# A change to a kernel

A Trainium2 kernel in raw Bass for eight cores. Each change is traced through the code before it is run; then its result is given, and at the end why.

## The inputs

From the reference program:

~~~python
D_MODEL = 1024
BATCH = 8
SEQ = 4096
DEPTH = 1
HEAD_DIM = 64
MIX_WIDTH = D_MODEL
ATTN_WIDTH = 3 * MIX_WIDTH // 4
N_ATTN_HEADS = ATTN_WIDTH // HEAD_DIM
CONV_WIDTH = MIX_WIDTH - ATTN_WIDTH
CONV_KERNEL = 31
DILATION_PATTERNS = ((128, 1), (512, 4), (2048, 16))
ROPE_DIM = HEAD_DIM // 4
ROPE_THETA = 500000.0
D_FF = 2816
FFN_CONV_KERNEL = 3
IN_PROJ_WIDTH = 3 * ATTN_WIDTH + 2 * CONV_WIDTH
DEEPNORM_ALPHA = (2.0 * DEPTH) ** 0.25
DEEPNORM_BETA = (8.0 * DEPTH) ** -0.25
LN_EPS = 1e-5
def setup_inputs(seed: int = 0) -> dict:
    key = jax.random.key(seed)
    ks = jax.random.split(key, 20)
    f32 = jnp.float32
    def nrm(k, shape, scale):
        return jax.random.normal(k, shape, f32) * scale
    x = jax.random.normal(ks[0], (BATCH, SEQ, D_MODEL), f32)
    positions = jnp.broadcast_to(jnp.arange(SEQ, dtype=jnp.int32)[None, :], (BATCH, SEQ))
    return {
        "x": x,
        "positions": positions,
        "w_in": nrm(ks[1], (DEPTH, D_MODEL, IN_PROJ_WIDTH), D_MODEL ** -0.5),
        "b_glu": nrm(ks[2], (DEPTH, 2 * CONV_WIDTH), 0.02),
        "conv_w": nrm(ks[3], (DEPTH, CONV_KERNEL, CONV_WIDTH), CONV_KERNEL ** -0.5),
        "conv_b": nrm(ks[4], (DEPTH, CONV_WIDTH), 0.02),
        "conv_ln_g": 1.0 + nrm(ks[5], (DEPTH, CONV_WIDTH), 0.02),
        "conv_ln_b": nrm(ks[6], (DEPTH, CONV_WIDTH), 0.02),
        "w_out": nrm(ks[7], (DEPTH, MIX_WIDTH, D_MODEL), DEEPNORM_BETA * MIX_WIDTH ** -0.5),
        "ln1_g": 1.0 + nrm(ks[8], (DEPTH, D_MODEL), 0.02),
        "ln1_b": nrm(ks[9], (DEPTH, D_MODEL), 0.02),
        "w_ffn_in": nrm(ks[10], (DEPTH, D_MODEL, 2 * D_FF), D_MODEL ** -0.5),
        "ffn_conv_w": nrm(ks[11], (DEPTH, FFN_CONV_KERNEL, D_FF), FFN_CONV_KERNEL ** -0.5),
        "ffn_conv_b": nrm(ks[12], (DEPTH, D_FF), 0.02),
        "w_ffn_out": nrm(ks[13], (DEPTH, D_FF, D_MODEL), DEEPNORM_BETA * D_FF ** -0.5),
        "ln2_g": 1.0 + nrm(ks[14], (DEPTH, D_MODEL), 0.02),
        "ln2_b": nrm(ks[15], (DEPTH, D_MODEL), 0.02),
    }
~~~

## The kernel

This version passes the check below. Parts that the changes do not touch are left out, as marked.

~~~python
import contextlib
import numpy as np
import concourse.bass as bass
import concourse.mybir as mybir
from concourse.bass_utils import run_bass_kernel_spmd
F32 = mybir.dt.float32
BF16 = mybir.dt.bfloat16
I32 = mybir.dt.int32
ALU = mybir.AluOpType
AF = mybir.ActivationFunctionType
S = 4096
D = 1024
NT = S // 128
IPW = 2816
DFF = 2816
NFC = DFF // 128
ALPHA = float(2.0 ** 0.25)
EPS = 1e-5
PI = float(np.pi)
INVF = [float(v) for v in np.power(np.float32(500000.0), -np.arange(8, dtype=np.float32) / np.float32(8)).astype(np.float32)]
PPW = 160
def AP(t, off, dims):
    return bass.AP(t, off, [list(d) for d in dims])
def attention_steps():
    steps = []
    for hp in range(6):
# ... lines 27 to 39 left out
PREFILL = 6
RATE = 1.17
def fused_schedule(steps):
# ... lines 43 to 45 left out
        for T in range(32 * p, 32 * p + 32):
# ... lines 47 to 49 left out
        atoms.append(("TT", 32 * p + 31))
    for tg in range(8):
        atoms += [("CV", (2 * tg + cc, part)) for cc in range(2) for part in range(4)] + [("CM", tg), ("CQ", tg)]
    seq = [("ldhp", 0), ("ldv16", 0)] + [("ldv", (0, i)) for i in range(4)]
    said = set()
    later = []
    turns = []
    wait_phase = []
    def say(ev):
        seq.append(ev)
        said.add(ev)
    def may(a):
        kind, x = a
        if kind in ("QK", "VV", "TT", "CM", "CQ") or x[1] == 0:
# ... lines 64 to 75 left out
        kind, x = a
# ... lines 77 to 84 left out
        if kind in ("QK", "VV", "TT"):
# ... lines 86 to 98 left out
                          [5, ("c5", 2 * x + 1)], [5, ("c6", 2 * x)], [6, ("c6", 2 * x + 1)]])
    def due():
        for it in later:
            it[0] -= 1
        for it in [it for it in later if it[0] <= 0]:
            later.remove(it)
            say(it[1])
        for p, ev in list(wait_phase):
            if p == 0 or ("qst", 8 * p + 7) in said:
                wait_phase.remove((p, ev))
                say(ev)
    credit = 0.0
    for _ in range(PREFILL * 2):
        due()
        for _ in range(2):
            if atoms and atoms[0][1] < 32 + PREFILL and may(atoms[0]):
                emit(atoms.pop(0))
    K = len(steps)
    wfi = 0
    say(("S", 0))
    for k in range(K + 3):
# ... lines 120 to 124 left out
        if 0 <= v < K and steps[v]["kind"] != 16:
            say(("V", v))
            s = steps[v]
            if s["kind"] == 4:
# ... lines 129 to 131 left out
                if s["h2"]:
                    later.append([2, ("ms", u // 2)])
                    nx = s["hp"] + 1
                    if nx < 6:
                        if s["w"] == 1:
                            wait_phase += [(nx // 2, ("ldhp", nx)), (nx // 2, ("ldv16", nx))]
                        for i in range(4):
                            if s["w"] == min(2 * i + 2, 7):
                                wait_phase.append((nx // 2, ("ldv", (nx, i))))
        due()
        if k % 6 == 5 and wfi < 44:
# ... lines 143 to 161 left out
    def out_tile(j):
        return [("A", (j, 0)), ("E", ("A", j, 0)), ("A", (j, 1)), ("E", ("A", j, 1))]
    for s in range(8):
        if s < 5:
            sch += out_tile(s) + [("S", ("A", s))]
# ... lines 167 to 197 left out
def build():
    nc = bass.Bass("TRN2", target_bir_lowering=False)
    def dram(name, shape, dt, kind):
        return nc.dram_tensor(name, shape, dt, kind=kind)
# ... lines 202 to 210 left out
    QTd = dram("QTd", [6, 128, S], BF16, "Internal")
    KTd = dram("KTd", [6, 128, S], BF16, "Internal")
    Vd = dram("Vd", [6, S, 192], BF16, "Internal")
# ... lines 214 to 218 left out
    NK = len(steps)
    seq = fused_schedule(steps)
    sched = mlp_schedule()
    with contextlib.ExitStack() as st:
        def sb(stack, name, shape, dt):
            return stack.enter_context(nc.sbuf_tensor(name, shape, dt))
        def sem(name):
            return st.enter_context(nc.semaphore(name))
        def sems(name, n):
            return [sem("%s%d" % (name, i)) for i in range(n)]
        ps = st.enter_context(nc.psum_tensor("ps", [128, 4096], F32))
        psb = ps.bitcast(BF16)
        def bank(b, n=512):
            return ps[:, b * 512: b * 512 + n]
        def bank16(b, n):
            return psb[:, b * 1024: b * 1024 + n]
# ... lines 235 to 238 left out
        mbase = sb(st, "s_mbase", [128, 256], BF16)
        m1 = sb(st, "s_m1", [128, 1024], BF16)
        m4 = sb(st, "s_m4", [128, 1024], BF16)
# ... lines 242 to 244 left out
        with contextlib.ExitStack() as su:
# ... lines 246 to 257 left out
            winf = sb(su, "p_winf", [128, 8, 768], BF16)
            xs = [sb(su, "p_xs%d" % i, [128, 8, 128], BF16) for i in range(4)]
            qk = [sb(su, "p_qk%d" % i, [128, 512], BF16) for i in range(2)]
            vt = [sb(su, "p_vt%d" % i, [128, 2, 192], BF16) for i in range(2)]
            qs = [sb(su, "p_qs%d" % i, [128, 4, 512], BF16) for i in range(2)]
            ra = [sb(su, "p_ra%d" % i, [128, 8, 16], F32) for i in range(2)]
            rb = [sb(su, "p_rb%d" % i, [128, 8, 16], F32) for i in range(2)]
# ... lines 265 to 274 left out
                xb = [sb(sa, "a_xb%d" % i, [128, D], BF16) for i in range(2)]
                xT = [sb(sa, "a_xT%d" % i, [128, 4, 8, 128], BF16) for i in range(2)]
                sgt = [sb(sa, "a_sg%d" % i, [128, 512], F32) for i in range(2)]
            qt = [sb(su, "c_qt%d" % i, [128, S], BF16) for i in range(2)]
            kt = [sb(su, "c_kt%d" % i, [128, S], BF16) for i in range(2)]
            v1 = sb(su, "c_v1", [128, 32, 192], BF16)
            v4 = sb(su, "c_v4", [128, 8, 4, 192], BF16)
# ... lines 282 to 303 left out
        l_pp, l_bc, l_pos = sem("l_pp"), sem("l_bc"), sem("l_pos")
        l_win, l_winc, l_wf = sems("l_win", 8), sems("l_winc", 8), sems("l_wf", 8)
        l_wout, l_wfo = sems("l_wout", 8), sems("l_wfo", 8)
        l_xf, l_xst, l_xs, l_vst, l_qst = sems("l_xf", 4), sems("l_xst", 2), sems("l_xs", 4), sems("l_vst", 2), sems("l_qst", 2)
        l_cost = sems("l_cost", 2)
        l_q, l_k, l_mst = sems("l_q", 2), sems("l_k", 2), sems("l_mst", 2)
        l_v1, l_v4, l_v16 = sems("l_v1_", 4), sems("l_v4_", 4), sems("l_v16_", 2)
        l_wfis = sems("l_wfis", 4)
        l_mx, l_xr, l_x1r, l_yst = sems("l_mx", 3), sems("l_xr", 2), sems("l_x1r", 2), sems("l_yst", 4)
        l_wb = sems("l_wb", 3)
        c_pool, c_mask, c_dg, c_rope, c_sin = [sem("c_" + n) for n in ("pool", "mask", "dg", "rope", "sin")]
# ... lines 315 to 317 left out
        b_cv, b_cva, b_sq, b_mean, b_msq, b_m2 = [sem("b_" + n) for n in ("cv", "cva", "sq", "mean", "msq", "m2")]
        b_var, b_rstd, b_n1, b_nx, b_e, b_co = [sem("b_" + n) for n in ("var", "rstd", "n1", "nx", "e", "co")]
        t_S, t_exp, t_mkP, t_mkD, t_pv = [sem("t_" + n) for n in ("S", "exp", "mkP", "mkD", "pv")]
        t_ln, t_rden, t_fin = [sem("t_" + n) for n in ("ln", "rden", "fin")]
        d_mf, d_ev, d_ssq, d_st, d_n, d_x1b, d_xh = [sem("d_" + n) for n in ("mf", "ev", "ssq", "st", "n", "x1b", "xh")]
        d_st0 = sem("d_st0")
        d_hg, d_hu, d_e2, d_e3, d_e4, d_e5, d_e6 = [sem("d_" + n) for n in ("hg", "hu", "e2", "e3", "e4", "e5", "e6")]
        N_POOLC = 17
        on_pool = [k % 3 == 0 for k in range(NK)]
        mkP_no, mkD_no, pv_no, ring_no = [], [], [], []
        nP = nD = nV = 0
# ... lines 329 to 338 left out
        index = {}
# ... lines 340 to 342 left out
        for T in range(32):
# ... lines 344 to 355 left out
        for kind, j in sched:
# ... lines 357 to 360 left out
        def ring_bank(r):
            return 6 + r % 2
# ... lines 363 to 404 left out
        def pe_vv(e, T):
            wait_turn(e, ("VV", T))
            for dc in range(8):
                i = e.matmul(bank(turn_bank[("VV", T)], 256), lhsT=xT[T // 4 % 2][:, T % 4, dc, :] if T < 32 else xs[T % 4][:, dc, :],
                             rhs=(win0 if T < 32 else winf)[:, dc, 512:768], start=(dc == 0), stop=(dc == 7))
            i.then_inc(a_pj, 1)
        def pe_tt(e, T):
            wait_turn(e, ("TT", T))
            e.wait_ge(a_rot, T + 1)
            for c in range(4):
                i = e.transpose(out=bank16(turn_bank[("TT", T)], 512)[:, c * 128:(c + 1) * 128],
                                in_=qk[T % 2][:, c * 128:(c + 1) * 128], identity=ident[:])
            i.then_inc(a_qktr, 1)
        def pe_front(e):
            def xtr(T):
                e.wait_ge(a_cast, T + 1)
                if T >= 2:
                    e.wait_ge(a_xev, T - 1)
                for dc in range(8):
                    i = e.transpose(out=bank16(3 + T % 2, 1024)[:, dc * 128:(dc + 1) * 128], in_=xb[T % 2][:, dc * 128:(dc + 1) * 128],
                                    identity=ident[:])
                i.then_inc(a_xtr, 1)
# ... lines 427 to 455 left out
        def wait_front(e):
            e.wait_ge(a_cvv, 16)
            e.wait_ge(a_sig, 16)
            e.wait_ge(a_u, 16)
            e.wait_ge(a_qkev, 32)
            for s_ in l_xst:
                e.wait_ge(s_, 16 * 4)
        def pe_fused(e):
            e.wait_ge(a_sig, 16)
            e.wait_ge(a_u, 16)
            for kind, x in seq:
                if kind == "S":
                    s = steps[x]
                    hp, lo, d = s["hp"], s["h2"] * 64, s["kind"]
                    if x == 0:
                        wait_front(e)
                    if x == index[(16, hp, 0, 0)]:
                        e.wait_ge(l_q[hp % 2], 16 * (hp // 2 + 1))
                        e.wait_ge(l_k[hp % 2], 16 * (hp // 2 + 1))
                    if x >= 2:
                        e.wait_ge(t_exp, x - 1)
                    o = (x % 2) * 1024
                    for (r, t, qlo, qhi, col) in s["pieces"]:
                        i = e.matmul(ps[:, o + col: o + col + qhi - qlo],
                                     lhsT=AP(kt[hp % 2], lo * S + r + d * 128 * t, [[S, 64], [d, 128]]),
                                     rhs=AP(qt[hp % 2], lo * S + r + d * qlo, [[S, 64], [d, qhi - qlo]]), start=True, stop=True)
                    i.then_inc(t_S, 1)
                elif kind == "V":
                    s = steps[x]
# ... lines 485 to 500 left out
                    if d == 1:
                        if u >= 2:
                            e.wait_ge(t_fin, u - 1)
                        for n, (r, t, qlo, qhi, col) in enumerate(s["pieces"]):
                            i = e.matmul(ps[:, o + qlo - 512 * w: o + qhi - 512 * w], lhsT=v1[:, t, vsl], rhs=p[:, col: col + qhi - qlo],
                                         start=(n == 0), stop=True, skip_group_check=True)
                        if w == 0:
                            last = index[(16, hp, h2, 7)]
                            e.wait_ge(t_mkP, mkP_no[last])
# ... lines 510 to 512 left out
                        for r in range(16):
                            for t in range(2):
                                if 2 * t <= w <= 5 + 2 * t:
                                    c = r * 384 + 192 * t + 32 * w - 64 * t
                                    i = e.matmul(AP(ps, o + r, [[4096, 128], [16, 32]]), lhsT=v16[hp % 2][:, t, r, vsl],
                                                 rhs=pt16[h2][:, c: c + 32], start=False, stop=True, skip_group_check=True)
                    else:
                        for (r, t, qlo, qhi, col) in s["pieces"]:
                            i = e.matmul(AP(ps, o + r + 4 * (qlo - 128 * w), [[4096, 128], [4, qhi - qlo]]), lhsT=v4[:, t, r, vsl],
                                         rhs=p[:, col: col + qhi - qlo], start=False, stop=True, skip_group_check=True)
                    i.then_inc(t_pv, 1)
                elif kind == "QK":
# ... lines 525 to 553 left out
        def wait_fused(e):
            e.wait_ge(t_pv, nV)
            e.wait_ge(t_fin, 96)
            e.wait_ge(t_mkP, nP)
            e.wait_ge(t_mkD, nD)
            e.wait_ge(b_msq, 8)
            e.wait_ge(b_co, 16)
            for s_ in l_mst:
                e.wait_ge(s_, 16 * 24)
            for s_ in l_cost:
                e.wait_ge(s_, 16 * 8)
# ... lines 565 to 619 left out
        def act_qk(e, T):
            e.wait_ge(a_pj, 2 * T + 1)
            if T >= 2:
                e.wait_ge(a_qktr, T - 1)
            e.activation(out=qk[T % 2][:], in_=bank(turn_bank[("QK", T)]), func=AF.Copy).then_inc(a_cp, 1)
        def act_front(e):
            def cast(T):
                e.wait_ge(l_xf[T % 4], 16 * (T // 4 + 1))
                if T >= 2:
                    e.wait_ge(a_xtr, T - 1)
                e.activation(out=xb[T % 2][:], in_=xf[T % 4][:], func=AF.Copy).then_inc(a_cast, 1)
# ... lines 631 to 648 left out
        def chunk_of(k):
            s = steps[k]
            o = (k % 2) * 1024
            if s["kind"] == 16:
                p = pt16[s["h2"]][:, s["rp"] * 768: s["rp"] * 768 + 768].rearrange("p (a b) -> p a b", b=384)
                return AP(ps, o, [[4096, 128], [512, 2], [1, 384]]), p, m16[:].rearrange("p (a b) -> p a b", b=384)
            p = pt[ring_no[k] % 4]
            first, last = s["w"] == 0, s["w"] == 7
            if s["kind"] == 1:
                a, b = (64 if first else 0), (960 if last else 1024)
                return ps[:, o + a: o + b], p[:, a:b], m1[:, a:b]
            a, b = (64 if first else 0), (192 if last else 256)
            return (AP(ps, o + a, [[4096, 128], [256, 4], [1, b - a]]), p[:].rearrange("p (r c) -> p r c", c=256)[:, :, a:b],
                    m4[:].rearrange("p (r c) -> p r c", c=256)[:, :, a:b])
        def act_fused(e):
            for kind, x in seq:
# ... lines 665 to 673 left out
                elif kind == "L":
                    hp, w, h2 = x // 16, x // 2 % 8, x % 2
                    num, den = (slice(0, 64), slice(64, 128)) if h2 == 0 else (slice(64, 128), slice(0, 64))
                    r_ = rd[x // 2 % 2]
                    e.wait_ge(t_pv, pv_no[index[(4, hp, h2, w)]])
                    if x >= 4:
                        e.wait_ge(t_fin, x - 3)
                    e.activation(out=r_[num, :], in_=bank(4 + x % 2)[den, :], func=AF.Ln).then_inc(t_ln, 1)
                    e.wait_ge(t_ln, x + 1)
                    e.activation(out=r_[num, :], in_=r_[num, :], func=AF.Exp, scale=-1.0).then_inc(t_rden, 1)
                elif kind == "qk":
                    act_qk(e, x)
                elif kind == "cv":
                    tg, cc = divmod(x, 2)
                    e.wait_ge(b_cv, x + 1)
                    if x == 0:
                        e.wait_ge(a_qkev, 96)
                        for s_ in l_vst:
                            e.wait_ge(s_, 16 * 48)
                        for s_ in l_qst:
                            e.wait_ge(s_, 32 * 12)
                    if x >= 4:
                        e.wait_ge(b_n1, x - 3)
# ... lines 697 to 721 left out
            def silu(n):
                e.wait_ge(d_e4, n + 1)
                if n >= 2:
                    e.wait_ge(d_e6, n - 1)
                e.activation(out=ss[n % 2][:], in_=tt_[n % 3][:].rearrange("p a b -> p (a b)"), func=AF.Silu).then_inc(d_e5, 1)
# ... lines 727 to 753 left out
        def ln_ev(j):
            return ring[("A" if j[0] == "A" else "O", (j[1], 1))]
        def dve_rope(e):
            n = 0
            def step(i):
                i.then_inc(c_rope, 1)
# ... lines 760 to 796 left out
        ROPE_TO_SIN = 9 + NT + 11
        def dve_rot(e, T):
            tt, o = T % 32, turn_bank[("QK", T)] * 512
            a, b = ra[T % 2], rb[T % 2]
            def pv3(lo, n):
                return AP(ps, o + lo, [[4096, 128], [64, 8], [1, n]])
            def csb(off, n):
                return AP(cs, tt * 32 + off, [[NT * 32, 128], [0, 8], [1, n]])
            e.wait_ge(a_cp, T + 1)
            if T >= 2:
                e.wait_ge(a_rot, T - 1)
            e.tensor_tensor(out=a[:], in0=pv3(0, 16), in1=csb(0, 16), op=ALU.mult)
            e.tensor_tensor(out=b[:, :, 0:8], in0=pv3(8, 8), in1=csb(16, 8), op=ALU.mult)
            e.tensor_tensor(out=b[:, :, 8:16], in0=pv3(0, 8), in1=csb(24, 8), op=ALU.mult).then_inc(a_rp, 1)
            e.wait_ge(a_rp, T + 1)
            e.tensor_tensor(out=AP(qk[T % 2], 0, [[512, 128], [64, 8], [1, 16]]), in0=a[:], in1=b[:], op=ALU.add).then_inc(a_rot, 1)
        def dve_vv(e, T):
            e.wait_ge(a_pj, 2 * T + 2)
            if T >= 2:
                e.wait_ge(l_vst[T % 2], 16 * (T // 2))
            e.tensor_copy(out=AP(vt[T % 2], 0, [[384, 128], [192, 2], [128, 2], [1, 64]]),
                          in_=bank(turn_bank[("VV", T)], 256).rearrange("p (a b c) -> p a b c", b=2, c=64)).then_inc(a_vev, 1)
        def dve_tt(e, T):
            g = T // 4
            e.wait_ge(a_qktr, T + 1)
            if T % 4 == 0 and g >= 2:
                e.wait_ge(l_qst[g % 2], 32 * (g // 2))
            e.tensor_copy(out=qs[g % 2][:, :, (T % 4) * 128:(T % 4 + 1) * 128],
                          in_=bank16(turn_bank[("TT", T)], 512).rearrange("p (c t) -> p c t", t=128)).then_inc(a_qkev, 1)
        def dve_front(e):
            def xev(T):
                g = T // 4
                e.wait_ge(a_xtr, T + 1)
                if T % 4 == 0 and g >= 2:
                    e.wait_ge(a_cvv, 2 * (g - 1))
                    e.wait_ge(l_xst[g % 2], 16 * (g // 2))
                e.tensor_copy(out=xT[g % 2][:, T % 4].rearrange("p c t -> p (c t)"), in_=bank16(3 + T % 2, 1024)).then_inc(a_xev, 1)
# ... lines 834 to 836 left out
            for T in range(32):
# ... lines 838 to 845 left out
                if T % 4 == 3:
                    g = T // 4
                    for cc in range(2):
# ... lines 849 to 851 left out
                        e.scalar_tensor_tensor(out=uTb[:, cc, 16 + g * 512: 16 + (g + 1) * 512], in0=bank(7), scalar=pp[:, 68 + cc:69 + cc],
                                               in1=sgt[n % 2][:], op0=ALU.add, op1=ALU.mult).then_inc(a_u, 1)
            dve_tt(e, 31)
        def dve_fused(e):
            e.wait_ge(c_mask, 16)
            for kind, x in seq:
                if kind == "X" and not on_pool[x]:
                    _, p, m = chunk_of(x)
                    e.wait_ge(t_exp, x + 1)
                    e.tensor_tensor(out=p, in0=p, in1=m, op=ALU.mult).then_inc(t_mkD, 1)
                elif kind == "M":
                    num = slice(0, 64) if x % 2 == 0 else slice(64, 128)
                    e.wait_ge(t_rden, x + 1)
                    if x >= 4:
                        e.wait_ge(l_mst[x // 2 % 2], 16 * (x // 4))
                    e.tensor_tensor(out=ms[x // 2 % 2][num, :], in0=bank(4 + x % 2)[num, :], in1=rd[x // 2 % 2][num, :],
                                    op=ALU.mult).then_inc(t_fin, 1)
                elif kind == "qk":
                    dve_rot(e, x)
                elif kind == "vv":
                    dve_vv(e, x)
                elif kind == "tt":
                    dve_tt(e, x)
                elif kind == "c2":
                    e.wait_ge(b_msq, x + 1)
                    e.wait_ge(b_m2, x + 1)
                    if x:
                        e.wait_ge(b_nx, 6 * x)
                    e.tensor_tensor(out=rstd[:], in0=bank(turn_bank[("CQ", x)]), in1=m2[:], op=ALU.subtract).then_inc(b_var, 1)
                    for cc in range(2):
                        e.tensor_tensor(out=cn[cc][:], in0=cva[(2 * x + cc) % 4][:], in1=bank(turn_bank[("CM", x)]),
                                        op=ALU.subtract).then_inc(b_n1, 1)
                elif kind == "c4":
                    tg, cc = divmod(x, 2)
                    e.wait_ge(b_rstd, 2 * tg + 2)
                    e.wait_ge(b_n1, x + 1)
                    e.tensor_tensor(out=cn[cc][:], in0=cn[cc][:], in1=rstd[:], op=ALU.mult).then_inc(b_nx, 1)
                    e.wait_ge(b_nx, 3 * x + 1)
                    if x >= 2:
                        e.wait_ge(b_co, x - 1)
                    e.tensor_scalar(out=cx[cc][:], in0=cn[cc][:], scalar1=pp[:, 64 + cc:65 + cc], scalar2=pp[:, 66 + cc:67 + cc],
                                    op0=ALU.mult, op1=ALU.add).then_inc(b_nx, 1)
                    e.wait_ge(b_nx, 3 * x + 2)
                    e.tensor_scalar_max(out=ce[cc][:], in0=cx[cc][:], scalar1=-60.0).then_inc(b_nx, 1)
                elif kind == "c6":
                    e.wait_ge(b_e, 3 * x + 3)
                    if x >= 2:
                        e.wait_ge(l_cost[x % 2], 16 * (x // 2))
                    e.tensor_tensor(out=co[x % 2][:], in0=cx[x % 2][:], in1=ce[x % 2][:], op=ALU.mult).then_inc(b_co, 1)
# ... lines 901 to 903 left out
            def gated(n):
                e.wait_ge(d_e5, n + 1)
                e.wait_ge(d_hu, n + 1)
                e.tensor_tensor(out=aT[:, n % NFC, :], in0=bank(4 + n % 2), in1=ss[n % 2][:], op=ALU.mult).then_inc(d_e6, 1)
# ... lines 908 to 959 left out
        def load_win(e, dst, p, sems_):
            for dc in range(8):
                src = win_d.ap()[dc * 128:(dc + 1) * 128, 0:2304].rearrange("p (a b c) -> p a b c", a=3, b=3)[:, :, p, :]
                e.dma_start(out=dst[:, dc, 0:768].rearrange("p (a c) -> p a c", a=3), in_=src).then_inc(sems_[dc], 16)
        def pool_front(e):
            e.memset(ident[:], 0.0).then_inc(c_pool, 1)
            e.wait_ge(c_pool, 1)
            e.affine_select(out=ident[:], in_=ident[:], compare_op=ALU.not_equal, fill=1.0, base=0, pattern=[[-1, 128]],
                            channel_multiplier=1).then_inc(c_pool, 1)
            load_win(e, win0, 0, l_win)
            for t in vt:
                e.memset(t[:], 1.0).then_inc(c_pool, 1)
            for dc in range(8):
                e.dma_start(out=win0[:, dc, 768:1280], in_=win_d.ap()[dc * 128:(dc + 1) * 128, 2304:2816]).then_inc(l_winc[dc], 16)
            e.memset(uTb[:], 0.0).then_inc(c_pool, 1)
            e.memset(onesf[:], 1.0 / 256.0).then_inc(c_pool, 1)
            e.memset(epsT[:], EPS).then_inc(c_pool, 1)
            e.memset(oneT[:], 1.0).then_inc(c_pool, 1)
            e.memset(mbase[:], 1.0).then_inc(c_pool, 1)
            e.wait_ge(c_pool, 9)
            e.affine_select(out=mbase[:], in_=mbase[:], compare_op=ALU.is_ge, fill=0.0, base=0, pattern=[[1, 256]],
                            channel_multiplier=-1).then_inc(c_pool, 1)
            e.wait_ge(c_pool, 10)
            e.affine_select(out=mbase[:], in_=mbase[:], compare_op=ALU.is_ge, fill=0.0, base=128, pattern=[[-1, 256]],
                            channel_multiplier=1).then_inc(c_pool, 1)
            e.wait_ge(c_pool, 11)
            col = 0
            for (j0, n) in ((192, 64), (64, 192), (0, 256), (0, 256), (0, 192), (0, 64)):
                e.tensor_copy(out=m1[:, col:col + n], in_=mbase[:, j0:j0 + n]).then_inc(c_pool, 1)
                col += n
            for (c0, j0, n) in ((0, 192, 64), (64, 64, 128), (192, 0, 64)):
                for r in range(4):
                    e.tensor_copy(out=m4[:, 256 * r + c0: 256 * r + c0 + n], in_=mbase[:, j0:j0 + n]).then_inc(c_mask, 1)
            for r in range(2):
                e.tensor_copy(out=m16[:, 384 * r: 384 * r + 192], in_=mbase[:, 64:256]).then_inc(c_mask, 1)
                e.tensor_copy(out=m16[:, 384 * r + 192: 384 * r + 384], in_=mbase[:, 0:192]).then_inc(c_mask, 1)
            load_win(e, winf, 1, l_wf)
            e.wait_ge(l_pp, 16)
            for cc in range(2):
                for j in range(31):
                    e.tensor_scalar_mul(out=dg[:, cc, j, :], in0=ident[:], scalar1=pp[:, cc * 31 + j: cc * 31 + j + 1]).then_inc(c_dg, 1)
        def pool_fused(e):
            todo = [(c, half) for c in range(NFC) for half in range(2)]
            e.wait_ge(c_mask, 16)
            e.wait_ge(c_pool, N_POOLC)
            for kind, x in seq:
                if kind == "X" and on_pool[x]:
                    _, p, m = chunk_of(x)
                    e.wait_ge(t_exp, x + 1)
                    e.tensor_tensor(out=p, in0=p, in1=m, op=ALU.mult).then_inc(t_mkP, 1)
                elif kind == "wfi":
                    c, half = todo[x]
                    src = wfi_d.ap()[:, half * DFF + c * 128: half * DFF + (c + 1) * 128].rearrange("(dc p) f -> p dc f", p=128)
                    dst = wfis_d.ap()[c].rearrange("p (dc f) -> p dc f", f=256)[:, :, half * 128:(half + 1) * 128]
                    e.dma_start(out=dst, in_=src).then_inc(l_wfis[c % 4], 16)
                elif kind == "wf2":
                    e.wait_ge(a_pj, 128)
                    load_win(e, winf, 2, l_wf)
            e.wait_ge(b_cv, 16)
            for dc in range(8):
                e.dma_start(out=wout_b[:, dc, :], in_=wout_d.ap()[dc * 128:(dc + 1) * 128, :]).then_inc(l_wout[dc], 16)
        def pool_mlp(e):
            wait_fused(e)
# ... lines 1023 to 1067 left out
        def sp_front(e):
            def load_x(T):
                if T >= 4:
                    e.wait_ge(a_cast, T - 3)
                e.dma_start(out=xf[T % 4][:], in_=x_d.ap()[T * 128:(T + 1) * 128, :]).then_inc(l_xf[T % 4], 16)
            load_x(0)
            load_x(1)
            e.dma_start(out=pos_i[:], in_=pos_d.ap()).then_inc(l_pos, 16)
            e.dma_start(out=pp[:], in_=pp_d.ap()).then_inc(l_pp, 16)
            load_x(2)
            load_x(3)
            for T in range(32):
                if T + 4 < 32:
                    load_x(T + 4)
                if T % 4 == 3:
                    g = T // 4
                    e.wait_ge(a_xev, T + 1)
                    e.dma_start(out=xTd.ap()[4 * g:4 * g + 4].rearrange("k p c -> p k c"),
                                in_=xT[g % 2][:].rearrange("p k c t -> p k (c t)")).then_inc(l_xst[g % 2], 16)
                store_v(e, T)
                if T % 4 == 0 and T:
# ... lines 1089 to 1092 left out
        def load_xs(e, T):
            if T == 32:
                for s_ in l_xst:
                    e.wait_ge(s_, 16 * 4)
            if T >= 36:
                e.wait_ge(a_pj, 2 * (T - 4) + 2)
            e.dma_start(out=xs[T % 4][:].rearrange("p c t -> p (c t)"), in_=xTd.ap()[T % 32]).then_inc(l_xs[T % 4], 16)
        def store_v(e, T):
            p, tt = divmod(T, 32)
            e.wait_ge(a_vev, T + 1)
            e.dma_start(out=Vd.ap()[2 * p:2 * p + 2, tt * 128:(tt + 1) * 128, :].rearrange("h t c -> t h c"), in_=vt[T % 2][:]).then_inc(l_vst[T % 2], 16)
        def store_qk(e, g):
            p, sg = divmod(g, 8)
            e.wait_ge(a_qkev, 4 * g + 4)
            for half, dst in ((0, QTd), (1, KTd)):
                e.dma_start(out=dst.ap()[2 * p:2 * p + 2, :, sg * 512:(sg + 1) * 512].rearrange("c p t -> p c t"),
                            in_=qs[g % 2][:, 2 * half:2 * half + 2, :]).then_inc(l_qst[g % 2], 16)
        def sp_fused(e):
            wait_front(e)
            for kind, x in seq:
                if kind == "ldhp":
                    p = x // 2
                    for s_ in l_qst:
                        e.wait_ge(s_, 32 * 4 * (p + 1))
                    for s_ in l_vst:
                        e.wait_ge(s_, 16 * 16 * (p + 1))
                    if x >= 2:
                        e.wait_ge(t_S, index[(4, x - 2, 1, 7)] + 1)
                    e.dma_start(out=qt[x % 2][:], in_=QTd.ap()[x]).then_inc(l_q[x % 2], 16)
                    e.dma_start(out=kt[x % 2][:], in_=KTd.ap()[x]).then_inc(l_k[x % 2], 16)
                elif kind == "ldv16":
                    if x >= 2:
                        e.wait_ge(t_pv, pv_no[index[(4, x - 2, 1, 7)]])
                    for t in range(2):
                        src = Vd.ap()[x, t * 2048:(t + 1) * 2048, :].rearrange("(p r) c -> p (r c)", r=16)
                        e.dma_start(out=v16[x % 2][:, t].rearrange("p r c -> p (r c)"), in_=src).then_inc(l_v16[x % 2], 16)
                elif kind == "ldv":
                    hp, i = x
                    if hp:
                        e.wait_ge(t_pv, pv_no[index[(4, hp - 1, 1, min(2 * i + 2, 7))]])
                    src = Vd.ap()[hp, i * 1024:(i + 1) * 1024, :].rearrange("(t p) c -> p t c", p=128)
                    e.dma_start(out=v1[:, 8 * i:8 * i + 8, :], in_=src).then_inc(l_v1[i], 16)
                    for t in (2 * i, 2 * i + 1):
                        src = Vd.ap()[hp, t * 512:(t + 1) * 512, :].rearrange("(p r) c -> p (r c)", r=4)
                        e.dma_start(out=v4[:, t].rearrange("p r c -> p (r c)"), in_=src).then_inc(l_v4[i], 16)
                elif kind == "ldx":
                    if x >= 36:
                        load_xs(e, x)
                elif kind == "vst":
                    store_v(e, x)
                elif kind == "qst":
                    store_qk(e, x)
                elif kind == "ms":
                    hp, w = divmod(x, 8)
                    e.wait_ge(t_fin, 2 * x + 2)
                    e.dma_start(out=mixTd.ap()[hp, :, w * 512:(w + 1) * 512], in_=ms[x % 2][:]).then_inc(l_mst[x % 2], 16)
                elif kind == "c6":
                    e.wait_ge(b_co, x + 1)
                    e.dma_start(out=mixTd.ap()[6 + x % 2, :, (x // 2) * 512:(x // 2 + 1) * 512], in_=co[x % 2][:]).then_inc(l_cost[x % 2], 16)
            e.wait_ge(b_cv, 16)
            e.dma_start(out=bcv[:], in_=bc_d.ap().partition_broadcast(128)).then_inc(l_bc, 16)
# ... lines 1154 to 1157 left out
            def load_a(j):
                if j >= 3:
                    e.wait_ge(d_mf, ring[("A", (j - 3, 1))] + 1)
                e.dma_start(out=mx[j % 3][:], in_=mixTd.ap()[:, :, j * 128:(j + 1) * 128].rearrange("c p t -> p c t")).then_inc(l_mx[j % 3], 16)
                if j >= 2:
                    e.wait_ge(d_ev, ring[("A", (j - 2, 1))] + 1)
                e.dma_start(out=xr[j % 2][:], in_=x_d.ap()[j * 128:(j + 1) * 128, :]).then_inc(l_xr[j % 2], 16)
            def load_res(tt):
                if tt >= 2:
                    e.wait_ge(d_ev, ring[("O", (tt - 2, 1))] + 1)
                li = ln_no[("A", tt)]
                e.wait_ge(l_yst[li % 4], 16 * (li // 4 + 1))
                e.dma_start(out=x1r[tt % 2][:], in_=x1d.ap()[tt * 128:(tt + 1) * 128, :]).then_inc(l_x1r[tt % 2], 16)
# ... lines 1171 to 1186 left out
            def _(e):
                pe_front(e)
                pe_fused(e)
                pe_mlp(e)
            @block.scalar
            def _(e):
                act_front(e)
                act_fused(e)
                act_mlp(e)
            @block.vector
            def _(e):
                dve_rope(e)
                dve_front(e)
                dve_fused(e)
                dve_mlp(e)
            @block.gpsimd
            def _(e):
                pool_front(e)
                pool_fused(e)
                pool_mlp(e)
            @block.sync
            def _(e):
                sp_front(e)
                sp_fused(e)
                sp_mlp(e)
    return nc
_NC_CACHE = {}
# ... lines 1214 to 1248 left out
def kernel(**inputs):
    if "nc" not in _NC_CACHE:
        _NC_CACHE["nc"] = build()
    nc = _NC_CACHE["nc"]
    maps = make_in_maps(inputs, 8)
    res = run_bass_kernel_spmd(nc, maps, core_ids=list(range(8)))
    return np.stack([np.asarray(r["out"], np.float32) for r in res.results], axis=0)
~~~

## The check

Each version is built for the chip and then run in the instruction-level simulator with its race detector on. The run must end, and the outputs must be finite and agree with the reference within bounds. A version can fail by a data race, a semaphore race, a deadlock, NaN or inf, wrong values, a read of memory that it has not written, or a refusal by the build. The simulator fills memory that was never written with NaN and refuses most reads of bytes that still belong to an earlier tile.

## Change 1, to the kernel above

~~~diff
--- before.py
+++ after.py
@@ -50,11 +50,15 @@
         atoms.append(("TT", 32 * p + 31))
     for tg in range(8):
         atoms += [("CV", (2 * tg + cc, part)) for cc in range(2) for part in range(4)] + [("CM", tg), ("CQ", tg)]
-    seq = [("ldhp", 0), ("ldv16", 0)] + [("ldv", (0, i)) for i in range(4)]
+    seq = []
     said = set()
     later = []
     turns = []
     wait_phase = []
+    def load_pair(hp):
+        for n in range(4):
+            later.extend([[n + 1, ("ldq", 4 * hp + n)], [n + 4, ("pm", 4 * hp + n)]])
+        later.append([5, ("ldv16", hp)])
     def say(ev):
         seq.append(ev)
         said.add(ev)
@@ -99,15 +103,20 @@
                           [5, ("c5", 2 * x + 1)], [5, ("c6", 2 * x)], [6, ("c6", 2 * x + 1)]])
     def due():
         for it in later:
-            it[0] -= 1
+            it[0] = it[0] - 1
         for it in [it for it in later if it[0] <= 0]:
             later.remove(it)
             say(it[1])
         for p, ev in list(wait_phase):
             if p == 0 or ("qst", 8 * p + 7) in said:
                 wait_phase.remove((p, ev))
-                say(ev)
+                if ev[0] == "pair":
+                    load_pair(ev[1])
+                else:
+                    say(ev)
     credit = 0.0
+    load_pair(0)
+    later.extend([[5, ("ldv", (0, i))] for i in range(4)])
     for _ in range(PREFILL * 2):
         due()
         for _ in range(2):
@@ -134,7 +143,7 @@
                     nx = s["hp"] + 1
                     if nx < 6:
                         if s["w"] == 1:
-                            wait_phase += [(nx // 2, ("ldhp", nx)), (nx // 2, ("ldv16", nx))]
+                            wait_phase.append((nx // 2, ("pair", nx)))
                         for i in range(4):
                             if s["w"] == min(2 * i + 2, 7):
                                 wait_phase.append((nx // 2, ("ldv", (nx, i))))
@@ -258,7 +267,7 @@
             winf = sb(su, "p_winf", [128, 8, 768], BF16)
             xs = [sb(su, "p_xs%d" % i, [128, 8, 128], BF16) for i in range(4)]
             qk = [sb(su, "p_qk%d" % i, [128, 512], BF16) for i in range(2)]
-            vt = [sb(su, "p_vt%d" % i, [128, 2, 192], BF16) for i in range(2)]
+            vt = [sb(su, "p_vt%d" % i, [128, 2, 192], BF16) for i in range(4)]
             qs = [sb(su, "p_qs%d" % i, [128, 4, 512], BF16) for i in range(2)]
             ra = [sb(su, "p_ra%d" % i, [128, 8, 16], F32) for i in range(2)]
             rb = [sb(su, "p_rb%d" % i, [128, 8, 16], F32) for i in range(2)]
@@ -275,6 +284,7 @@
                 xb = [sb(sa, "a_xb%d" % i, [128, D], BF16) for i in range(2)]
                 xT = [sb(sa, "a_xT%d" % i, [128, 4, 8, 128], BF16) for i in range(2)]
                 sgt = [sb(sa, "a_sg%d" % i, [128, 512], F32) for i in range(2)]
+            stg = [sb(su, "c_stg%d" % i, [128, 1024], BF16) for i in range(4)]
             qt = [sb(su, "c_qt%d" % i, [128, S], BF16) for i in range(2)]
             kt = [sb(su, "c_kt%d" % i, [128, S], BF16) for i in range(2)]
             v1 = sb(su, "c_v1", [128, 32, 192], BF16)
@@ -304,9 +314,9 @@
         l_pp, l_bc, l_pos = sem("l_pp"), sem("l_bc"), sem("l_pos")
         l_win, l_winc, l_wf = sems("l_win", 8), sems("l_winc", 8), sems("l_wf", 8)
         l_wout, l_wfo = sems("l_wout", 8), sems("l_wfo", 8)
-        l_xf, l_xst, l_xs, l_vst, l_qst = sems("l_xf", 4), sems("l_xst", 2), sems("l_xs", 4), sems("l_vst", 2), sems("l_qst", 2)
+        l_xf, l_xst, l_xs, l_vst, l_qst = sems("l_xf", 4), sems("l_xst", 2), sems("l_xs", 4), sems("l_vst", 4), sems("l_qst", 2)
         l_cost = sems("l_cost", 2)
-        l_q, l_k, l_mst = sems("l_q", 2), sems("l_k", 2), sems("l_mst", 2)
+        l_stg, l_k, l_mst = sems("l_stg", 4), sems("l_k", 2), sems("l_mst", 2)
         l_v1, l_v4, l_v16 = sems("l_v1_", 4), sems("l_v4_", 4), sems("l_v16_", 2)
         l_wfis = sems("l_wfis", 4)
         l_mx, l_xr, l_x1r, l_yst = sems("l_mx", 3), sems("l_xr", 2), sems("l_x1r", 2), sems("l_yst", 4)
@@ -318,11 +328,12 @@
         b_cv, b_cva, b_sq, b_mean, b_msq, b_m2 = [sem("b_" + n) for n in ("cv", "cva", "sq", "mean", "msq", "m2")]
         b_var, b_rstd, b_n1, b_nx, b_e, b_co = [sem("b_" + n) for n in ("var", "rstd", "n1", "nx", "e", "co")]
         t_S, t_exp, t_mkP, t_mkD, t_pv = [sem("t_" + n) for n in ("S", "exp", "mkP", "mkD", "pv")]
+        t_pm = sem("t_pm")
         t_ln, t_rden, t_fin = [sem("t_" + n) for n in ("ln", "rden", "fin")]
         d_mf, d_ev, d_ssq, d_st, d_n, d_x1b, d_xh = [sem("d_" + n) for n in ("mf", "ev", "ssq", "st", "n", "x1b", "xh")]
         d_st0 = sem("d_st0")
         d_hg, d_hu, d_e2, d_e3, d_e4, d_e5, d_e6 = [sem("d_" + n) for n in ("hg", "hu", "e2", "e3", "e4", "e5", "e6")]
-        N_POOLC = 17
+        N_POOLC = 11
         on_pool = [k % 3 == 0 for k in range(NK)]
         mkP_no, mkD_no, pv_no, ring_no = [], [], [], []
         nP = nD = nV = 0
@@ -470,15 +481,21 @@
                     if x == 0:
                         wait_front(e)
                     if x == index[(16, hp, 0, 0)]:
-                        e.wait_ge(l_q[hp % 2], 16 * (hp // 2 + 1))
+                        e.wait_ge(t_pm, 4 * (hp + 1))
                         e.wait_ge(l_k[hp % 2], 16 * (hp // 2 + 1))
                     if x >= 2:
                         e.wait_ge(t_exp, x - 1)
                     o = (x % 2) * 1024
                     for (r, t, qlo, qhi, col) in s["pieces"]:
-                        i = e.matmul(ps[:, o + col: o + col + qhi - qlo],
-                                     lhsT=AP(kt[hp % 2], lo * S + r + d * 128 * t, [[S, 64], [d, 128]]),
-                                     rhs=AP(qt[hp % 2], lo * S + r + d * qlo, [[S, 64], [d, qhi - qlo]]), start=True, stop=True)
+                        n = qhi - qlo
+                        k_ = AP(kt[hp % 2], lo * S + r + d * 128 * t, [[S, 64], [d, 128]])
+                        if d == 16:
+                            q_ = AP(qt[hp % 2], lo * S + r * 256 + qlo, [[S, 64], [1, n]])
+                        elif d == 4:
+                            q_ = AP(qt[hp % 2], lo * S + r * 256 + qlo // 4, [[S, 64], [1024, 4], [1, n // 4]])
+                        else:
+                            q_ = AP(qt[hp % 2], lo * S + qlo // 16, [[S, 64], [256, 16], [1, n // 16]])
+                        i = e.matmul(ps[:, o + col: o + col + n], lhsT=k_, rhs=q_, start=True, stop=True)
                     i.then_inc(t_S, 1)
                 elif kind == "V":
                     s = steps[x]
@@ -502,8 +519,8 @@
                         if u >= 2:
                             e.wait_ge(t_fin, u - 1)
                         for n, (r, t, qlo, qhi, col) in enumerate(s["pieces"]):
-                            i = e.matmul(ps[:, o + qlo - 512 * w: o + qhi - 512 * w], lhsT=v1[:, t, vsl], rhs=p[:, col: col + qhi - qlo],
-                                         start=(n == 0), stop=True, skip_group_check=True)
+                            i = e.matmul(AP(ps, o + qlo // 16 - 32 * w, [[4096, 128], [32, 16], [1, (qhi - qlo) // 16]]), lhsT=v1[:, t, vsl],
+                                         rhs=p[:, col: col + qhi - qlo], start=(n == 0), stop=True, skip_group_check=True)
                         if w == 0:
                             last = index[(16, hp, h2, 7)]
                             e.wait_ge(t_mkP, mkP_no[last])
@@ -514,11 +531,11 @@
                             for t in range(2):
                                 if 2 * t <= w <= 5 + 2 * t:
                                     c = r * 384 + 192 * t + 32 * w - 64 * t
-                                    i = e.matmul(AP(ps, o + r, [[4096, 128], [16, 32]]), lhsT=v16[hp % 2][:, t, r, vsl],
+                                    i = e.matmul(ps[:, o + 32 * r: o + 32 * r + 32], lhsT=v16[hp % 2][:, t, r, vsl],
                                                  rhs=pt16[h2][:, c: c + 32], start=False, stop=True, skip_group_check=True)
                     else:
                         for (r, t, qlo, qhi, col) in s["pieces"]:
-                            i = e.matmul(AP(ps, o + r + 4 * (qlo - 128 * w), [[4096, 128], [4, qhi - qlo]]), lhsT=v4[:, t, r, vsl],
+                            i = e.matmul(AP(ps, o + 32 * r + qlo // 4 - 32 * w, [[4096, 128], [128, 4], [1, (qhi - qlo) // 4]]), lhsT=v4[:, t, r, vsl],
                                          rhs=p[:, col: col + qhi - qlo], start=False, stop=True, skip_group_check=True)
                     i.then_inc(t_pv, 1)
                 elif kind == "QK":
@@ -689,7 +706,7 @@
                     if x == 0:
                         e.wait_ge(a_qkev, 96)
                         for s_ in l_vst:
-                            e.wait_ge(s_, 16 * 48)
+                            e.wait_ge(s_, 16 * 24)
                         for s_ in l_qst:
                             e.wait_ge(s_, 32 * 12)
                     if x >= 4:
@@ -812,9 +829,9 @@
             e.tensor_tensor(out=AP(qk[T % 2], 0, [[512, 128], [64, 8], [1, 16]]), in0=a[:], in1=b[:], op=ALU.add).then_inc(a_rot, 1)
         def dve_vv(e, T):
             e.wait_ge(a_pj, 2 * T + 2)
-            if T >= 2:
-                e.wait_ge(l_vst[T % 2], 16 * (T // 2))
-            e.tensor_copy(out=AP(vt[T % 2], 0, [[384, 128], [192, 2], [128, 2], [1, 64]]),
+            if T >= 4:
+                e.wait_ge(l_vst[T % 4], 16 * (T // 4))
+            e.tensor_copy(out=AP(vt[T % 4], 0, [[384, 128], [192, 2], [128, 2], [1, 64]]),
                           in_=bank(turn_bank[("VV", T)], 256).rearrange("p (a b c) -> p a b c", b=2, c=64)).then_inc(a_vev, 1)
         def dve_tt(e, T):
             g = T // 4
@@ -853,7 +870,7 @@
                                                in1=sgt[n % 2][:], op0=ALU.add, op1=ALU.mult).then_inc(a_u, 1)
             dve_tt(e, 31)
         def dve_fused(e):
-            e.wait_ge(c_mask, 16)
+            e.wait_ge(c_mask, 22)
             for kind, x in seq:
                 if kind == "X" and not on_pool[x]:
                     _, p, m = chunk_of(x)
@@ -864,8 +881,9 @@
                     e.wait_ge(t_rden, x + 1)
                     if x >= 4:
                         e.wait_ge(l_mst[x // 2 % 2], 16 * (x // 4))
-                    e.tensor_tensor(out=ms[x // 2 % 2][num, :], in0=bank(4 + x % 2)[num, :], in1=rd[x // 2 % 2][num, :],
-                                    op=ALU.mult).then_inc(t_fin, 1)
+                    e.tensor_tensor(out=ms[x // 2 % 2][num, :].rearrange("p (m r) -> p r m", r=16),
+                                    in0=bank(4 + x % 2)[num, :].rearrange("p (r m) -> p r m", r=16),
+                                    in1=rd[x // 2 % 2][num, :].rearrange("p (r m) -> p r m", r=16), op=ALU.mult).then_inc(t_fin, 1)
                 elif kind == "qk":
                     dve_rot(e, x)
                 elif kind == "vv":
@@ -985,11 +1003,13 @@
             e.wait_ge(c_pool, 11)
             col = 0
             for (j0, n) in ((192, 64), (64, 192), (0, 256), (0, 256), (0, 192), (0, 64)):
-                e.tensor_copy(out=m1[:, col:col + n], in_=mbase[:, j0:j0 + n]).then_inc(c_pool, 1)
+                e.tensor_copy(out=m1[:, col:col + n].rearrange("p (r m) -> p r m", r=16),
+                              in_=AP(mbase, j0, [[256, 128], [1, 16], [16, n // 16]])).then_inc(c_mask, 1)
                 col += n
             for (c0, j0, n) in ((0, 192, 64), (64, 64, 128), (192, 0, 64)):
                 for r in range(4):
-                    e.tensor_copy(out=m4[:, 256 * r + c0: 256 * r + c0 + n], in_=mbase[:, j0:j0 + n]).then_inc(c_mask, 1)
+                    e.tensor_copy(out=m4[:, 256 * r + c0: 256 * r + c0 + n].rearrange("p (r m) -> p r m", r=4),
+                                  in_=AP(mbase, j0, [[256, 128], [1, 4], [4, n // 4]])).then_inc(c_mask, 1)
             for r in range(2):
                 e.tensor_copy(out=m16[:, 384 * r: 384 * r + 192], in_=mbase[:, 64:256]).then_inc(c_mask, 1)
                 e.tensor_copy(out=m16[:, 384 * r + 192: 384 * r + 384], in_=mbase[:, 0:192]).then_inc(c_mask, 1)
@@ -1000,13 +1020,20 @@
                     e.tensor_scalar_mul(out=dg[:, cc, j, :], in0=ident[:], scalar1=pp[:, cc * 31 + j: cc * 31 + j + 1]).then_inc(c_dg, 1)
         def pool_fused(e):
             todo = [(c, half) for c in range(NFC) for half in range(2)]
-            e.wait_ge(c_mask, 16)
+            e.wait_ge(c_mask, 22)
             e.wait_ge(c_pool, N_POOLC)
             for kind, x in seq:
                 if kind == "X" and on_pool[x]:
                     _, p, m = chunk_of(x)
                     e.wait_ge(t_exp, x + 1)
                     e.tensor_tensor(out=p, in0=p, in1=m, op=ALU.mult).then_inc(t_mkP, 1)
+                elif kind == "pm":
+                    hp, i = divmod(x, 4)
+                    if hp >= 2 and i == 0:
+                        e.wait_ge(t_S, index[(4, hp - 2, 1, 7)] + 1)
+                    e.wait_ge(l_stg[i], 16 * (hp + 1))
+                    e.tensor_copy(out=AP(qt[hp % 2], 64 * i, [[S, 128], [256, 16], [1, 64]]),
+                                  in_=AP(stg[i], 0, [[1024, 128], [1, 16], [16, 64]])).then_inc(t_pm, 1)
                 elif kind == "wfi":
                     c, half = todo[x]
                     src = wfi_d.ap()[:, half * DFF + c * 128: half * DFF + (c + 1) * 128].rearrange("(dc p) f -> p dc f", p=128)
@@ -1074,11 +1101,11 @@
             load_x(1)
             e.dma_start(out=pos_i[:], in_=pos_d.ap()).then_inc(l_pos, 16)
             e.dma_start(out=pp[:], in_=pp_d.ap()).then_inc(l_pp, 16)
-            load_x(2)
-            load_x(3)
+            for T in range(2, 8):
+                load_x(T)
             for T in range(32):
-                if T + 4 < 32:
-                    load_x(T + 4)
+                if T + 8 < 32:
+                    load_x(T + 8)
                 if T % 4 == 3:
                     g = T // 4
                     e.wait_ge(a_xev, T + 1)
@@ -1100,7 +1127,7 @@
         def store_v(e, T):
             p, tt = divmod(T, 32)
             e.wait_ge(a_vev, T + 1)
-            e.dma_start(out=Vd.ap()[2 * p:2 * p + 2, tt * 128:(tt + 1) * 128, :].rearrange("h t c -> t h c"), in_=vt[T % 2][:]).then_inc(l_vst[T % 2], 16)
+            e.dma_start(out=Vd.ap()[2 * p:2 * p + 2, tt * 128:(tt + 1) * 128, :].rearrange("h t c -> t h c"), in_=vt[T % 4][:]).then_inc(l_vst[T % 4], 16)
         def store_qk(e, g):
             p, sg = divmod(g, 8)
             e.wait_ge(a_qkev, 4 * g + 4)
@@ -1110,16 +1137,20 @@
         def sp_fused(e):
             wait_front(e)
             for kind, x in seq:
-                if kind == "ldhp":
-                    p = x // 2
-                    for s_ in l_qst:
-                        e.wait_ge(s_, 32 * 4 * (p + 1))
-                    for s_ in l_vst:
-                        e.wait_ge(s_, 16 * 16 * (p + 1))
-                    if x >= 2:
-                        e.wait_ge(t_S, index[(4, x - 2, 1, 7)] + 1)
-                    e.dma_start(out=qt[x % 2][:], in_=QTd.ap()[x]).then_inc(l_q[x % 2], 16)
-                    e.dma_start(out=kt[x % 2][:], in_=KTd.ap()[x]).then_inc(l_k[x % 2], 16)
+                if kind == "ldq":
+                    hp, i = divmod(x, 4)
+                    if i == 0:
+                        p = hp // 2
+                        for s_ in l_qst:
+                            e.wait_ge(s_, 32 * 4 * (p + 1))
+                        for s_ in l_vst:
+                            e.wait_ge(s_, 16 * 8 * (p + 1))
+                        if hp >= 2:
+                            e.wait_ge(t_S, index[(4, hp - 2, 1, 7)] + 1)
+                        e.dma_start(out=kt[hp % 2][:], in_=KTd.ap()[hp]).then_inc(l_k[hp % 2], 16)
+                    if hp:
+                        e.wait_ge(t_pm, x - 3)
+                    e.dma_start(out=stg[i][:], in_=QTd.ap()[hp, :, 1024 * i:1024 * (i + 1)]).then_inc(l_stg[i], 16)
                 elif kind == "ldv16":
                     if x >= 2:
                         e.wait_ge(t_pv, pv_no[index[(4, x - 2, 1, 7)]])
~~~

### Trace

1. Hunks in order.
 - `seq = []` and `load_pair`: initial `ldhp`/`ldv16`/`ldv` become `later` entries `ldq`, `pm`, `ldv16`, `ldv`.
 - `due` and `wait_phase`: a `"pair"` event expands through `load_pair`.
 - `vt`: 2 to 4 buffers, [128, 2, 192] BF16. New `stg`: four [128, 1024] BF16.
 - Semaphores: `l_vst` 2 to 4, `l_q` replaced by `l_stg` (4), new `t_pm`. `N_POOLC` 17 to 11.
 - `pe_fused`: wait on `t_pm`; Q is read residue-major; PV outputs are residue-major.
 - ACT `cv` wait 48 to 24; `dve_vv` slot mod 4; `c_mask` 16 to 22; `M` permutes back.
 - Pool: `m1`, `m4` permuted, `m1` now counted on `c_mask`; new `pm` copy.
 - SP: `load_x` eight ahead; `store_v` slots mod 4; `ldq` replaces `ldhp`.

2. Layout of Q. `pm` i writes `AP(qt, 64*i, [[S,128],[256,16],[1,64]])` from `stg` with steps `[1,16],[16,64]`: token 1024i + 16m + r goes to 256r + 64i + m. Step 16 pieces read `r*256 + qlo`, token 16·qlo + r: right. Step 4: dilated index n is token r + 4n, residue r + 4(n%4), m = n//4, so `[1024,4],[1,n/4]` from `r*256 + qlo//4` matches. Step 1: `[256,16],[1,n/16]` from `qlo//16` matches. The moving pattern has partition step S, equal to the row of `qt`.

3. PV outputs. Step 1 writes `[32,16],[1,n/16]` from `qlo//16 - 32w`; step 16 writes 32 columns at 32r; step 4 writes `32r + qlo//4 - 32w` with `[128,4]`, that is, residue r + 4b at 32(r + 4b). All name column 32·residue + m of the 512-column bank. `M` views the bank and `rd` as `(r m)` and `ms` as `(m r)`, so tokens come out as 16m + r. `L` is elementwise and keeps the order. The layouts agree.

4. Masks. For `m1` with j0 = 192, n = 64, the output is `(r m)` and the input is `[1,16],[16,4]`: query 16m + r, matching the score order. `m4` uses `[1,4],[4,n/4]`, matching step 4. `c_mask` increments: 6 for `m1`, 12 for `m4`, 4 for `m16`, total 22. Both 22 waits need every copy.

5. `c_pool` counts, since `m1` left that semaphore and `vt` doubled. Increments in the order of `pool_front`: `ident` memset 1, `ident` affine 2, then `for t in vt: e.memset(t[:], 1.0).then_inc(c_pool, 1)` gives 3, 4, 5, 6 (before: 3, 4). Then `uTb` 7, `onesf` 8, `epsT` 9, `oneT` 10, `mbase` memset 11, first `mbase` affine 12, second 13.
 Before the change: `uTb` 5, `onesf` 6, `epsT` 7, `oneT` 8, `mbase` memset 9, affines 10 and 11, six `m1` copies to 17. There the waits 9, 10 and 11 each named the previous write of `mbase`, and 17 was the total.

6. Do the literal waits still name those writes? No hunk alters `e.wait_ge(c_pool, 9)` or `e.wait_ge(c_pool, 10)`, and `e.wait_ge(c_pool, 11)` is a context line. Now 9 is met by `epsT`, while the `mbase` memset is two increments later. The first `affine_select(out=mbase[:], in_=mbase[:], ...)` therefore reads and rewrites `mbase` without a wait on its memset. Wait 10 is met by `oneT`, so the second affine has no wait on the first. Wait 11 is met by the `mbase` memset, so the `m1`, `m4` and `m16` copies have no wait on either affine.

7. Does Pool's own order close that? Every access here is in place on 128 partitions, so each core touches its own 16. The Trainium skill says in the GPSIMD page that completion gates only what waits on an instruction's semaphore and does not hold back the next Pool instruction; its measured stale case is about partitions of a different core, so that warning does not by itself prove stale bytes here. The printed kernel nevertheless puts a wait between such pairs on one engine: `wait_ge(c_pool, 1)` between the `ident` memset and affine, the old 9/10/11, `a_rp` between two DVE operations, `t_ln` between two ACT operations, and Pool's own `c_mask` wait before its masking. Nothing else printed orders the three `mbase` pairs: a read after write with no semaphore on the completion, on every schedule.

8. `N_POOLC = 11` is the old 17 minus six, missing the two new memsets; the total is 13. For `pool_fused` the 22 on `c_mask` covers the masks. Other users of `c_pool` stand in lines left out and are not judged.

9. `vt` slots. T = 0..95 gives 24 stores per slot, so `16 * 24` on each of four is all. `dve_vv` T = 4 waits `l_vst[0] >= 16`; T = 95 waits `l_vst[3] >= 368`, 23 stores. `16 * 8 * (p + 1)` is one phase per slot. These hold.

10. `load_x` eight ahead. `load_x(7)` waits `a_cast >= 4`; iteration T waits `a_cast >= T + 5` before `store_v(T)`. Could that form a cycle? Cast T+4 needs `a_xtr >= T + 3`, so transpose T+2, which needs `a_xev >= T + 1`. `dve_vv` up to T+3 needs only store T-1, issued an iteration earlier. The first evacuation of group g needs the `xT` store of g-2, issued at 4g-5. Those printed waits point backwards; the order inside the ACT and PE front loops is partly left out.

11. `stg` and `t_pm`. `ldq` x waits `t_pm >= x - 3`, which is `pm` x-4, the previous reader of that `stg`. `pm` waits `l_stg[i] >= 16 * (hp + 1)`, one load per pair. For hp >= 2, `pm` i = 0 waits `t_S` past the last score of hp-2, closing the overwrite of `qt`; i = 1..3 follow that wait in the queue. PE waits `4 * (hp + 1)`, all four copies. `stg` is first written after `wait_front` on SP, which covers the earlier scope. All counts close.

12. One smaller place: a `"pair"` and an `ldv` released in the same `due` would put `ldv` ahead of `ldq`'s `l_vst` waits. Whether both are ever held together depends on schedule lines left out. The space total cannot be formed; growth is about 9.5 KiB per partition.

13. Ranking. The new layout, slots and staging close. The unordered `mbase` accesses occur in the setup, before any attention step, in every schedule. With a race detector on, the forecast is a data race on `mbase` in SBUF between Pool's memset and its `affine_select`; the residual doubt is whether the detector accepts Pool's program order for such a pair.

Verdict before the run: it fails with a data race (chance of passing: 9 in 100).

### Result

The version failed with a data race.

~~~text
RaceCondition: Single-core race (core 0)
READ(s_mbase) without proper synchronization with prior op WRITE(s_mbase) which is Pool instruction #31, but this READ is only synchronized with Pool instructions through #29.
Prior Instruction I-25403 :  PL Memset out=[dt.bfloat16@s_mbase_set:[[256, 128], [1, 256]]] mode=Const constant=16256  update:S[c_pool]++1
Current Instruction I-25405 :  PL TensorScalarAffineSelect out=[dt.bfloat16@s_mbase_set:[[256, 128], [1, 256]]] in=[R[Pool_zero], dt.bfloat16@s_mbase_set:[[256, 128], [1, 256]]] base=0 pattern=[[1, 256]] channel_multiplier=-1 compare_op=AluOpType.is_ge fill_value=nan  update:S[c_pool]++1
~~~

## Trying a fix

Steps 5, 6 and 8 found it: Memset I-25403, Pool #31, raises `c_pool` to 11; affine I-25405 waits for 9, `epsT`, #29. Counting `vt[2]` and `vt[3]` on their own semaphore restores 9, 10, 11 and every left-out literal; in this patch `dve_vv` waits there.

~~~diff
--- before.py
+++ after.py
@@ -323,4 +323,5 @@
         l_wb = sems("l_wb", 3)
         c_pool, c_mask, c_dg, c_rope, c_sin = [sem("c_" + n) for n in ("pool", "mask", "dg", "rope", "sin")]
+        c_vt = sem("c_vt")
         a_cast, a_xtr, a_xev, a_pj, a_cp, a_rp = [sem("a_" + n) for n in ("cast", "xtr", "xev", "pj", "cp", "rp")]
         a_rot, a_vev, a_qktr, a_qkev = [sem("a_" + n) for n in ("rot", "vev", "qktr", "qkev")]
@@ -830,4 +831,6 @@
         def dve_vv(e, T):
             e.wait_ge(a_pj, 2 * T + 2)
+            if T == 2:
+                e.wait_ge(c_vt, 2)
             if T >= 4:
                 e.wait_ge(l_vst[T % 4], 16 * (T // 4))
@@ -986,6 +989,8 @@
                             channel_multiplier=1).then_inc(c_pool, 1)
             load_win(e, win0, 0, l_win)
-            for t in vt:
+            for t in vt[:2]:
                 e.memset(t[:], 1.0).then_inc(c_pool, 1)
+            for t in vt[2:]:
+                e.memset(t[:], 1.0).then_inc(c_vt, 1)
             for dc in range(8):
                 e.dma_start(out=win0[:, dc, 768:1280], in_=win_d.ap()[dc * 128:(dc + 1) * 128, 2304:2816]).then_inc(l_winc[dc], 16)
~~~

`c_pool` again ends at 11, equal to `N_POOLC`, and each `mbase` wait names the write before it. The new wait orders both new memsets before `dve_vv` of T = 2, hence before their stores. Risks are one more semaphore, a left-out wait that still expects 17, and faults that the early stop hid: the order of `"pair"` and `ldv` from step 12, or the deeper `load_x`. None of these is certain from the printed lines. Chance of passing: 77 in 100.

The patched version passed the check.

The pass confirms that the three `mbase` waits name their writers again and that the new memsets are ordered before `dve_vv`; the patched version was not run on a chip. It cures the fault and gives up no part of the change. `c_pool` ends at 11, and the run ended, so it met no left-out wait for 12 to 17. The choice guessed partly at left-out lines. The run did not test the `c_vt` wait alone.

## Why change 1 failed

The deciding rule comes from the message: a read must be synchronized with the prior write even when both are Pool instructions. In the kernel before the change, each of the waits 9, 10 and 11 on `c_pool` named exactly the last write of `mbase` and protected these lines.

Chip: unclear. Both instructions start at partition 0, so each core reads what it wrote itself. The GPSIMD page measures stale reads of partitions that a different core wrote, and does not settle this same-core case. Not run.

The trace in hindsight. The forecast was right. Steps 5 to 7 decided it. Step 7 is false in "Every access here is in place on 128 partitions": the copies read `mbase` and write `m1`, `m4` and `m16`. Its finding is unharmed. The result settles step 13's doubt: the detector does not accept Pool's program order for this pair. Step 8's short total is gone in the patched version: the two new memsets count on `c_vt`, so `c_pool` ends at 11, which is `N_POOLC`. The users of `c_pool` on other engines stand in left-out lines. Steps 10 and 12 rested partly on left-out lines; the pass of the patched version, which keeps those hunks, clears them for the simulator only.

To carry over. When a change adds or removes increments of a shared setup semaphore, here by growing a list whose loop increments `c_pool`, recount every literal wait on it and every total such as `N_POOLC`, and name the write each value now reaches, waits in unchanged lines included.
